# A change to a kernel

A Trainium2 kernel in Tile. Each change is traced through the code before it is run; then its result is given, and at the end why.

## The inputs

From the reference program:

~~~python
D_MODEL = 1024
BATCH = 1
SEQ = 1024
DEPTH = 1
PLE_DIM = 256
HEAD_DIM = 64
FOX_HEADS = 8
SB_HEADS = 8
FOX_WIDTH = FOX_HEADS * HEAD_DIM
SB_WIDTH = SB_HEADS * HEAD_DIM
D_FF = 2816
Q_BLOCK = 128
EPS = 1e-6
FORGET_BIAS_INIT = 2.0
IN_SIZES = (FOX_WIDTH, FOX_WIDTH, FOX_WIDTH, FOX_HEADS, SB_WIDTH, SB_WIDTH, SB_WIDTH, D_MODEL, D_MODEL)
IN_WIDTH = 3 * FOX_WIDTH + FOX_HEADS + 3 * SB_WIDTH + 2 * D_MODEL
kernel_name = "hybrid_fox_stickbreak_macaron_ple"
_drawn_inputs = setup_inputs
def setup_inputs(seed: int = 0) -> dict:
    key = jax.random.key(seed)
    ks = jax.random.split(key, 24)
    def w(k, shape, fan_in):
        return jax.random.normal(k, shape, jnp.float32) * (fan_in ** -0.5)
    def gain(k, shape):
        return 1.0 + 0.05 * jax.random.normal(k, shape, jnp.float32)
    L = DEPTH
    return {
        "x": jax.random.normal(ks[0], (BATCH, SEQ, D_MODEL), jnp.float32),
        "p": jax.random.normal(ks[1], (DEPTH, BATCH, SEQ, PLE_DIM), jnp.float32),
        "ffn1_norm": gain(ks[2], (L, D_MODEL)),
        "ffn1_w_gate": w(ks[3], (L, D_MODEL, D_FF), D_MODEL),
        "ffn1_w_up": w(ks[4], (L, D_MODEL, D_FF), D_MODEL),
        "ffn1_w_down": w(ks[5], (L, D_FF, D_MODEL), D_FF),
        "mix_norm": gain(ks[6], (L, D_MODEL)),
        "w_in": w(ks[7], (L, D_MODEL, IN_WIDTH), D_MODEL),
        "forget_bias": FORGET_BIAS_INIT + 0.1 * jax.random.normal(ks[8], (L, FOX_HEADS), jnp.float32),
        "q_norm": gain(ks[9], (L, HEAD_DIM)),
        "k_norm": gain(ks[10], (L, HEAD_DIM)),
        "w_branch_fox": w(ks[11], (L, FOX_WIDTH, D_MODEL), FOX_WIDTH),
        "w_branch_sb": w(ks[12], (L, SB_WIDTH, D_MODEL), SB_WIDTH),
        "w_out": w(ks[13], (L, D_MODEL, D_MODEL), D_MODEL),
        "ffn2_norm": gain(ks[14], (L, D_MODEL)),
        "ffn2_w_gate": w(ks[15], (L, D_MODEL, D_FF), D_MODEL),
        "ffn2_w_up": w(ks[16], (L, D_MODEL, D_FF), D_MODEL),
        "ffn2_w_down": w(ks[17], (L, D_FF, D_MODEL), D_FF),
        "ple_norm": gain(ks[18], (L, D_MODEL)),
        "w_ple_gate": w(ks[19], (L, D_MODEL, D_MODEL), D_MODEL),
        "w_ple_proj": w(ks[20], (L, PLE_DIM, D_MODEL), PLE_DIM),
    }
def setup_inputs(seed=0):
    import zlib
    import numpy as np
    out = dict(_drawn_inputs(seed))
    spreads = {}
    factors = {'ffn1_norm': 2.688,
     'forget_bias': 33.536,
     'q_norm': 7.221,
     'k_norm': 7.121,
     'ffn2_norm': 3.37,
     'ple_norm': 56.208}
    for name, (base, spread) in spreads.items():
        noise = np.random.default_rng([zlib.crc32(name.encode()), seed]).standard_normal(out[name].shape)
        drawn = base * np.exp(spread * noise) if base else spread * noise
        out[name] = __import__('jax').numpy.asarray(drawn.astype(out[name].dtype))
    for name, factor in factors.items():
        out[name] = (out[name] * factor).astype(out[name].dtype)
    return out
~~~

## The kernel

This version passes the check below. Parts that the changes do not touch are left out, as marked.

~~~python
from contextlib import ExitStack
from itertools import chain as seq, islice
import types
import concourse.bass as bass
import concourse.tile as tile
from concourse import mybir
from concourse._compat import with_exitstack
from concourse.masks import make_identity
F32 = mybir.dt.float32
F32R = mybir.dt.float32r
BF16 = mybir.dt.bfloat16
AF = mybir.ActivationFunctionType
ALU = mybir.AluOpType
AX = mybir.AxisListType
NOSYNC = mybir.DependencyInfo(mybir.DependencyClass.NoSync, mybir.DependencyReason.DATA)
P = 128
S = 1024
D = 1024
FF = 2816
KD = D // P
NT = S // P
NF = FF // 256
HD = 64
# ... lines 24 to 29 stand in the diff
SIZE = {"X": 4096, "H": 4096, "RAW": 1088, "WH": 1088, "WL": 1088, "T": 1024, "GF": 1024, "RN": 1024,
        "Q": 1024, "KH": 1024, "KL": 1024, "Y": 1088, "PT": 1024, "G": 1024}
FQ, FK, FV, FL, SQ, SK, SV, GFOX, GSB = 0, 512, 1024, 1536, 1544, 2056, 2568, 3080, 4104
@with_exitstack
def tile_hybrid_decoder_layer(
    ctx: ExitStack,
    tc: tile.TileContext,
    x, xt, p, ffn1_norm, ffn1_w_gate, ffn1_w_up, ffn1_w_down, mix_norm, w_in, forget_bias,
    q_norm, k_norm, w_branch_fox, w_branch_sb, w_out, ffn2_norm, ffn2_w_gate, ffn2_w_up,
    ffn2_w_down, ple_norm, w_ple_gate, w_ple_proj, out,
):
    nc = tc.nc
    cp = ctx.enter_context(tc.tile_pool(name="const", bufs=1))
    st = ctx.enter_context(tc.tile_pool(name="stats", bufs=4))
    sb = ctx.enter_context(tc.tile_pool(name="sb", bufs=2))
    pp = ctx.enter_context(tc.tile_pool(name="pp", bufs=2, space=bass.MemoryType.PSUM))
    dp = ctx.enter_context(tc.tile_pool(name="dram", bufs=1, space=bass.MemoryType.DRAM))
    uid = [0]
    def nm(s):
        uid[0] += 1
        return f"{s}_{uid[0]}"
    def slot(tag, shape, dt=F32):
        n = 1
        for d in shape[1:]:
            n *= d
        t = sb.tile([P, SIZE[tag]], dt, tag=tag, bufs=BUFS[tag], name=nm(tag))[0:shape[0], 0:n]
        if len(shape) == 2:
            return t
        names = "abcd"[:len(shape) - 1]
        return t.rearrange(f"p ({' '.join(names)}) -> p {' '.join(names)}", **dict(zip(names, shape[1:])))
    def stat(shape, tag, bufs=4):
        return st.tile(shape, F32, tag=tag, bufs=bufs, name=nm(tag))
    ring = [0, 0]
    def bank(tag):
        return pp.tile([P, 512], F32, tag=tag, bufs=PSUM[tag], name=nm("ps"))
    def ps1():
        ring[0] += 1
        return bank(("pt", "pf", "pt", "pf")[ring[0] % 4])
    def ps2():
        ring[1] += 1
        return bank(("sc", "sc", "sc", "av")[ring[1] % 4])
    last = {}
    manual = [False]
    def pe(ins):
        order("pe", ins)
    def order(key, ins):
        prev = last.get(key)
        if prev is not None and not manual[0]:
            tc.add_manual_dep(ins.ins, prev.ins.name, NOSYNC, reason="order")
        last[key] = ins
    def f(ap):
        return ap.bitcast(F32)
    def run(steps):
        for _ in steps:
            pass
    def weave(steps, side):
        done = 0
        for _ in steps:
# ... lines 88 to 91 left out
    def split(hi, lo, src, eng_hi, eng_lo, ordered=False):
        a = nc.scalar.copy(hi, src) if eng_hi is nc.scalar else eng_hi.tensor_copy(hi, src)
        b = eng_lo.tensor_sub(lo, src, f(hi))
        if ordered:
            order("act" if eng_hi is nc.scalar else "dve", a)
            order("dve", b)
# ... lines 98 to 102 left out
        for src in pieces:
# ... lines 104 to 107 left out
    def wsplit(raw, nk, n, tags=("WH", "WL"), eng_lo=nc.gpsimd):
        hi = whigh(raw, nk, n, tags[0])
        return hi, wlow(raw, hi, nk, n, tags[1], eng_lo)
    def whigh(raw, nk, n, tag):
        hi = slot(tag, [P, nk, n], F32R)
        order("wh", nc.scalar.copy(hi[:], raw[:]))
        return hi
    def wlow(raw, hi, nk, n, tag, eng_lo=nc.gpsimd):
        lo = slot(tag, [P, nk, n], F32R)
# ... lines 117 to 120 left out
        for part in parts:
# ... lines 122 to 125 left out
    def kp(w):
        return w.rearrange("(k p) n -> p k n", p=P)
# ... lines 128 to 141 left out
    gd = dp.tile([16, P, S], F32, name="gates")
    fd = dp.tile([NH, S], F32, name="forget_sums")
# ... lines 144 to 149 left out
        N = {"x": X, "g": gains[:, i, :], "h": {}}
# ... lines 151 to 157 left out
        z, ps = last["zero"], bank("av")
        for _ in range(n):
# ... lines 160 to 164 left out
    def squares(N, j, tag, eng=nc.vector):
# ... lines 166 to 175 left out
    def square(N, k, tag=None):
# ... lines 177 to 179 left out
    def fold(N, i=None):
# ... lines 181 to 187 left out
    def totals(N, ps, on_act=True):
# ... lines 189 to 197 left out
    def roots(N, on_act=True):
# ... lines 199 to 205 left out
    def repeat(N, on_act=True):
        dst, src = by_token(N["sum"][:, 1, :]), N["rs"][:].unsqueeze(2).broadcast_to([P, 4, P])
# ... lines 208 to 222 left out
    def low(N, j, eng=nc.vector):
# ... lines 224 to 227 left out
    def block_sums(out, g1, g2, tags, eng=nc.gpsimd):
# ... lines 229 to 236 left out
    def make_down(wdown, hid, chunks, scale, sum_tags):
# ... lines 238 to 265 left out
        def load_hid(c, i, held=None):
# ... lines 267 to 283 left out
        def prep(c, i, parts=(1, 0)):
            wt = D_[c, *((0, 0), (1, 0), ("t2",), ("t1",), (1, 1), (0, 1), (1, 0))[i]]
            for which in parts:
                k = 0
                for s in wt if which else A_.pop((c, i), ()):
                    k = operand(c, i, which, k, s)
            if parts == (1,):
                return
            if c + 1 < len(chunks):
                if i == 3:
                    wd_block(c + 1, 0, 0, ("WH", "WH"))
                    wd_block(c + 1, 1, 0, (("RAW", "RAW"), ("WL", "WL"))[(c + 1) % 2])
                elif i == 5:
                    wd_block(c + 1, 0, 1, ("T", "T"))
                    wd_block(c + 1, 1, 1, ("T", "T"))
# ... lines 299 to 301 left out
        def product(c, i, X):
            g = 0 if i in (0, 2, 5, 6) else 1
            fresh = i in (0, 1, 3)
            if fresh:
                groups[g] = [bank(t) for t in (("sc", "sc", "sc", "av"), ("pt", "pf", "pt", "pf"))[g]]
            act, wt = OP.pop((c, i))
            nk = chunks[c][1] - chunks[c][0]
            half, d = PR[i][2]
            def matmuls(t, between=None):
                n = 0
                for a, b in ((0, 0), (0, 1), (1, 0)):
                    for k in range(nk):
                        if n == 6 and between:
                            between()
                        pe(nc.tensor.matmul(groups[g][t][:], wt[:, b, k, t * P:(t + 1) * P], act[:, a, k, :], start=(fresh and n == 0), stop=(i in (6, 1, 4) and n == 3 * nk - 1), skip_group_check=True))
                        n += 1
            def evict(t):
                xs = X[half][:, 4 * d + t, :]
                if scale == 1.0:
                    nc.vector.tensor_add(xs, groups[g][t][:], xs)
                else:
                    nc.vector.scalar_tensor_tensor(xs, groups[g][t][:], scale, xs, ALU.mult, ALU.add)
            return matmuls, evict
        return types.SimpleNamespace(wd_block=wd_block, wd_sums=wd_sums, load_hid=load_hid, operand=operand, prep=prep, after=after, product=product, chunks=chunks)
    def ffn(N, wg, wu, wd, next_gain, resid, hid, tags, entry, tail):
        wsrc = [kp(w[0]) for w in (wg, wu)]
        wdown = wd[0].rearrange("(j k p) n -> k p j n", k=2, p=P)
        LA = 4
        nm_ = 2 * NF
        seqn = [(1, 5), (2, 5), (1, 6), (2, 6), (1, 7), (2, 7), (1, 3), (2, 3), (3, 1), (3, 2), (1, 4), (2, 4), (3, 6), (3, 5), (3, 7)]
# ... lines 332 to 336 left out
        B = {}
        W, hls, E = {}, {}, {}
# ... lines 339 to 342 left out
        def load(n):
            f0 = n // 2 * 256
            W[n] = {"r": [slot(t, [P, 4, 256]) for t in tags["raw"].get(n, (("WH", "WH"), ("KH", "KL"))[n % 2])]}
            for kh in range(2):
                nc.sync.dma_start(W[n]["r"][kh][:], wsrc[n % 2][:, 4 * kh:4 * kh + 4, f0:f0 + 256])
        def part(n, m):
            r = W[n]["r"]
            one, two = slice(0, P), slice(P, 256)
            if m in (6, 7):
                return W[n]["s"][:, 7 - m]
            return {1: r[0][:, :, one], 5: r[0][:, :, two], 2: r[1][:, :, one], 3: r[1][:, :, one], 4: r[1][:, :, two]}[m]
        def plain(f_, half, parts=(0, 1), out=True):
# ... lines 355 to 358 left out
            for kh in parts:
                hl, rb = hls[0, ((1, 2), (5, 4))[f_][kh]], B[("12", 3)[kh]] if half else N[0]["B"][kh]
# ... lines 361 to 370 left out
        def sums(n, eng=nc.gpsimd):
            W[n]["s"] = slot(tags["sum"].get(n, "RAW"), [P, 2, 4, P])
            a11, a21, a22, s3, s2 = part(n, 1), part(n, 5), part(n, 4), part(n, 7), part(n, 6)
            eng.tensor_sub(s3, a11, a21)
            eng.tensor_add(a21, a21, a22)
            eng.tensor_sub(s2, a21, a11)
        def last_sum(n, eng=nc.gpsimd):
            eng.tensor_sub(part(n, 2), part(n, 2), part(n, 6))
        def prep(n, m):
            if m == (6 if n == 3 else 1) and n > 2:
                sums(n, nc.vector if n == 3 else nc.gpsimd)
                if n == 3:
                    last_sum(n)
            k = turns["hl"]
            turns["hl"] += 1
            tag = tags["hl"][k] if k < len(tags["hl"]) else ("WL", "WL", "WL", "Q", "Q", "PT")[k % 6]
            hl = hls[n, m] = slot(tag, [P, 2, 4, P], F32R)
            split(hl[:, 0], hl[:, 1], part(n, m), nc.scalar, nc.vector)
            if m == 2 and n > 3:
                last_sum(n)
            if m == (4 if 0 < n < 3 else 3) and n + 2 < nm_:
                load(n + 2)
        bank_of = {}
        def product(n, m):
            key = (n, {1: "b", 6: "b", 7: "b", 4: "b", 2: "a", 5: "d", 3: "d"}[m])
            if m in (1, 2, 5):
                bank_of[key] = bank({"b": "sc", "a": "pt", "d": "pf"}[key[1]])
            ps = bank_of[key]
            first, final = m in (1, 2, 5), m in (4, 2, 3)
            hl = hls.pop((n, m))
            i = 0
            for a, b in ((0, 0), (1, 0), (0, 1)):
                for k in range(4):
                    pe(nc.tensor.matmul(ps[:], hl[:, a, k, :], rhs(m, b, k), start=(first and i == 0), stop=(final and i == 11), skip_group_check=True))
                    i += 1
            return ps
        def rhs(m, b, k):
            return right(B[m], b, k)
        def right(t, b, k):
            if isinstance(t, list):
                return t[b + k // 2 * 2][:, k % 2, :]
            return t[:, b, k, :]
        def evict(n, m, ps):
# ... lines 414 to 416 left out
            e1, e2 = E[n]
# ... lines 418 to 436 left out
            g1, g2 = E[n - 1]
            if m == 7:
                nc.vector.tensor_mul(g2[:, 1, :], g2[:, 1, :], e2[:, 1, :])
            elif m == 4:
                nc.vector.tensor_mul(g2[:, 0, :], g2[:, 0, :], ps[:])
                nc.sync.dma_start(hid[j, :, 1:3, :], g2[:])
            elif m == 3:
                nc.vector.tensor_mul(g1[:], g1[:], e1[:])
                nc.sync.dma_start(hid[j, :, 0, :], g1[:, 0, :])
        def hidden_sums(n, tags):
            j = n // 2
            block_sums(hid[j], *E[n - 1], tags)
            del E[n], E[n - 1]
        C = {}
        def wa(i):
            return N[1]["h"][i]
        def wb(i):
            return N[1]["h"][2 + i]
        def pair(m, b, i):
            return B[m][:, b, 2 * i:2 * i + 2, :]
# ... lines 457 to 459 left out
        def combo_a(i):
            if i == 0:
                B[1], B[2] = N[0]["B"]
                B[3] = [slot("T", [P, 2, 512], F32R) for _ in range(4)]
                B["12"] = slot("X", [P, 2, 4, 512], F32R)
            split(pair("12", 0, i), pair("12", 1, i), wa(i)[:], nc.scalar, nc.vector)
            split(B[3][2 * i][:], B[3][2 * i + 1][:], wb(i)[:], nc.scalar, nc.vector)
        def combo_t(i):
            if i == 0:
                B[5] = slot("H", [P, 2, 4, 512], F32R)
            t1 = C[i] = N[0]["h"][i]
            nc.vector.tensor_sub(t1[:], wa(i)[:], t1[:])
            nc.scalar.copy(pair(5, 0, i), t1[:])
        def combo_l(i):
            nc.vector.tensor_sub(pair(5, 1, i), C[i][:], f(pair(5, 0, i)))
        def combo_u(i):
            nc.vector.tensor_sub(wa(i)[:], wb(i)[:], wa(i)[:])
            nc.vector.tensor_sub(wb(i)[:], wb(i)[:], C[i][:])
        def combo_s(i, m):
            if i == 0:
                B[m] = slot("H" if m == 6 else "X", [P, 2, 4, 512], F32R)
            split(pair(m, 0, i), pair(m, 1, i), (wb(i) if m == 6 else wa(i))[:], nc.scalar, nc.vector)
        def combo_d(i):
            nc.vector.tensor_sub(wa(i)[:], f(pair(2, 0, i)), wb(i)[:])
            nc.vector.tensor_add(wa(i)[:], wa(i)[:], f(pair(2, 1, i)))
        def combo_e(i):
            if i == 0:
                B[4] = slot("X", [P, 2, 4, 512], F32R)
# ... lines 488 to 494 stand in the diff
            if i == 1 and t % 2:
                squares(a, t // 2, tags_[0][t // 2], nc.gpsimd)
            elif i == 4:
                if t == 1:
                    squares(a, 2, tags_[0][2])
                elif t > 1:
                    square(a, 4 + t, tags_[0][3] if t == 2 else None)
                if t == 2:
                    fold(a)
                elif t == 3:
                    fold(a, 0)
                    fold(a, 1)
            elif i == 5:
                if t == 0.5:
                    totals(a, bank("pt"))
                elif t == 1:
                    repeat(a)
                    squares(b, 2, tags_[1][0])
                elif t == 2:
                    spread(a, bank("pf"))
# ... lines 515 to 517 left out
                elif t == 3:
# ... lines 519 to 523 left out
            elif i == 6:
# ... lines 525 to 528 left out
                elif t == 1:
# ... lines 530 to 533 left out
                elif t == 2:
# ... lines 535 to 542 left out
        with tc.manual_schedule():
            entry(dict(m=combo_m, a=combo_a, t=combo_t, l=combo_l, u=combo_u, s=combo_s, load=load, prep=prep, sums=sums, last_sum=last_sum, plain=plain, silu=silu, product=product, evict=evict, norms=last_norms))
# ... lines 545 to 569 left out
            X = [slot("X", [P, KD, 512]) for _ in range(2)]
# ... lines 571 to 620 left out
    win = w_in[0]
    hT = []
    lfs = cp.tile([P, NT, NH], F32, name="log_f")
    NAT = (("WH", "WL"), ("WH", "WL"))
# ... lines 625 to 646 left out
    def weights(cell, ahead=2):
# ... lines 648 to 652 left out
    def v_out(cell, t, ps):
        v2 = cell["v"]
        src = ps.rearrange("p (h d) -> p h d", h=4)
# ... lines 656 to 658 left out
    def fetch(*cells):
        for c in cells:
            c["raw"] = wraw_load(*c["of"])
    def place(*cells):
        for c in cells:
            last["wh"] = last.get("high", last["wh"])
            c["w"] = wsplit(c.pop("raw"), *c["of"][1:], c["to"])
    def at(unit, *calls):
        cost, steps = unit
        def begun():
            for call, cells in calls:
                call(*cells)
            yield from steps
        return cost, begun()
    def v_units(col, extra, cell):
        n = 256 + extra
        add_load(cell, lambda: mix_nat([(col, col + n)], NAT))
        def unit(t):
            weights(cell)
            if t == 0:
                cell["v"] = slot("X", [P, NT, 4, P], F32R)
            ps = bank("pf")
            yield from nat_steps(ps, t, cell["w"], n, hT)
            v_out(cell, t, ps[:, :256])
            if extra:
                nc.vector.tensor_copy(lfs[:, t, :], ps[:, 256:264])
        return [(24 * 0.109, unit(t)) for t in range(NT)]
    def fox_cols(pair):
        return (FQ + pair * P, FQ + pair * P + P), (FK + pair * P, FK + pair * P + P)
    def fox_qk_units(pair, cell, col=None, vcell=None, sq_tag="PT"):
# ... lines 689 to 692 left out
        def unit(t):
# ... lines 694 to 704 left out
            src = ps[:, :256].rearrange("p (s h d) -> p s h d", s=2, h=2)
# ... lines 706 to 718 left out
    def fill_stacks(stacks, ps, cs, gain=None):
        Q, KH, KL = stacks
# ... lines 721 to 745 left out
    def sb_stack_units(head, out_cell):
        c0 = head * HD
        add_load(out_cell, lambda: wload([kp(win)[:, :, SQ + c0:SQ + c0 + HD], kp(win)[:, :, SK + c0:SK + c0 + HD]], KD, P))
        def unit(half):
            weights(out_cell)
            if half == 0:
                out_cell["st"] = new_stacks()
            ps = bank("pf")
            yield from feat_steps(ps, half, out_cell["w"])
            fill_stacks(out_cell["st"], ps, slice(half * 512, half * 512 + 512))
        return [(24 * 0.216, unit(0)), (24 * 0.216, unit(1))]
    def g_units(m, tags=None):
        cell = {}
        src = [kp(win)[:, :, GFOX + m * P:GFOX + m * P + P]]
        if tags:
            cell = stage(src, KD, P, tags)
        else:
            add_load(cell, lambda: wload(src, KD, P))
        def unit(half):
            ps = bank("pf")
            yield from feat_steps(ps, half, cell["w"] if tags else weights(cell))
            g = slot("PT", [P, 512])
            if m < KD:
                nc.vector.tensor_copy(g[:], ps[:])
            else:
                order("act", nc.scalar.activation(g[:], ps[:], AF.Sigmoid))
            nc.sync.dma_start(gd[m, :, half * 512:half * 512 + 512], g[:])
        units = [(24 * 0.216, unit(0)), (24 * 0.216, unit(1))]
        return (units, cell) if tags else units
    def forget_logs(wk):
        bB = stat([P, NH], "fbias", 1)
        nc.sync.dma_start(bB[:], forget_bias[0].partition_broadcast(P))
        y = lfs[:]
        nc.vector.tensor_add(y, y, bB[:].unsqueeze(1).broadcast_to([P, NT, NH]))
        y = lfs[:].rearrange("p a b -> p (a b)")
        e, d, s, s2, acc = (wk[:, i, :] for i in range(5))
        nc.scalar.activation(e, y, AF.Abs)
        nc.scalar.activation(e, e, AF.Exp, scale=-1.0)
        nc.vector.tensor_scalar(d, e, 2.0, None, ALU.add)
        nc.vector.reciprocal(d, d)
        nc.vector.tensor_mul(s, e, d)
        nc.vector.tensor_mul(s2, s, s)
        nc.vector.tensor_scalar(acc, s2, 2.0 / 17, 2.0 / 15, ALU.mult, ALU.add)
        for i in range(6, -1, -1):
            nc.vector.tensor_mul(acc, acc, s2)
            nc.vector.tensor_scalar(acc, acc, 2.0 / (2 * i + 1), None, ALU.add)
        nc.vector.tensor_mul(acc, acc, s)
        nc.vector.scalar_tensor_tensor(y, y, 0.0, acc, ALU.min, ALU.subtract)
        run = wk[:, 5, :].rearrange("p (a b) -> p a b", a=NT)
        nc.vector.tensor_copy(run[:, 0, :], lfs[:, 0, :])
        for i in range(1, NT):
# ... lines 797 to 813 stand in the diff
    def seg(n):
        return (1, n) if n <= 512 else (2, n // 2)
    def scan(*args):
        order("dve", nc.vector.tensor_tensor_scan(*args))
    def scores(step, fill, later=None):
        step["pr"] = []
        Q, KH, KL = step["st"]["st"]
        fox = step["fox"]
        for i in (2 * step["c"], 2 * step["c"] + 1):
            n = (i + 1) * P
            na, w = seg(n)
            d0 = n - P
            T = slot("T", [P, S])
            if fox:
# ... lines 828 to 830 left out
                nc.gpsimd.tensor_add(T[:, d0:n], fb[:, d0:n], mask_fox[:])
                nm_ = 0
            else:
                G = slot("GF", [P, S])
                R = slot("RN", [P, S])
            for a in range(na):
                c0, c1 = a * w, (a + 1) * w
                ps = bank("sc")
                q = Q[:, i * P:(i + 1) * P]
                pe(nc.tensor.matmul(ps[:, :w], q, KH[:, c0:c1], start=True, stop=False))
                pe(nc.tensor.matmul(ps[:, :w], q, KL[:, c0:c1], start=False, stop=True))
                if fox:
                    for x0, x1, add in ((c0, min(c1, d0), fb), (max(c0, d0), c1, T)):
                        if x0 < x1:
                            nc.vector.tensor_tensor_reduce(T[:, x0:x1], add[:, x0:x1], ps[:, x0 - c0:x1 - c0], -1.0, m[:, nm_ - 1:nm_] if nm_ else 3e38, ALU.add, ALU.min, m[:, nm_:nm_ + 1])
                            nm_ += 1
                else:
                    nc.scalar.activation(G[:, c0:c1], ps[:, :w], AF.Sigmoid, scale=-(HD ** -0.5))
                    nc.scalar.activation(T[:, c0:c1], ps[:, :w], AF.Sigmoid, scale=HD ** -0.5)
            if fox:
                nc.scalar.activation(T[:, :n], T[:, :n], AF.Exp, bias=m[:, nm_ - 1:nm_], scale=-1.0, accum_out=l[:])
                nc.vector.reciprocal(l[:], l[:])
                nc.gpsimd.tensor_mul(T[:, :n], T[:, :n], l[:].broadcast_to([P, n]))
            else:
                nc.gpsimd.affine_select(T[:, d0:n], T[:, d0:n], [[-1, P]], ALU.is_ge, 0.0, base=-1, channel_multiplier=1)
                cut = (i + 1) // 2 * P if i > 2 else 0
                def right(T=T, G=G, R=R, n=n, d0=d0, cut=cut):
                    z0 = max(d0, 1)
                    scan(R[:, z0 - 1:n - 1][:, ::-1], G[:, z0:n][:, ::-1], mask_sb[:, z0 - d0:P][:, ::-1], 1.0, ALU.mult, ALU.max)
                    if d0:
                        scan(R[:, cut:d0 - 1][:, ::-1], G[:, cut + 1:d0][:, ::-1], G[:, cut + 1:d0][:, ::-1], R[:, d0 - 1:d0], ALU.mult, ALU.bypass)
                    nc.gpsimd.tensor_mul(T[:, cut:n - 1], T[:, cut:n - 1], R[:, cut:n - 1])
                def left(T=T, G=G, R=R, cut=cut):
# ... lines 864 to 873 left out
    def apply(step, fill, later=()):
# ... lines 875 to 877 left out
        av = bank("av")
        pts = {}
        def transposes(kpair):
# ... lines 881 to 888 left out
            pt = slot("PT", [P, 2, 512], F32R)
# ... lines 890 to 895 left out
            pts[kpair] = pt
        def values(kpair):
            pt = pts[kpair]
            mm = []
            for kb in (2 * kpair, 2 * kpair + 1):
                for b in range(2):
                    c0 = (kb % 2) * 256
                    if kb < 2 * c + 1:
                        mm.append((av[:, 0:256], v2[:, kb, hd, :], pt[:, b, c0:c0 + 256]))
                    else:
                        mm.append((av[:, P:256], v2[:, kb, hd, :], pt[:, b, c0:c0 + P]))
            if kpair == c:
                mm = [mm[0], mm[2], mm[3], mm[1]]
            for i, (o, lh, r) in enumerate(mm):
                pe(nc.tensor.matmul(o, lh, r, start=(kpair == c and i == 0), stop=(kpair == 0 and i == 3)))
        def turn_and_scan(kpair):
            transposes(kpair)
            if later and kpair == c:
                later.pop(0)()
            fill()
# ... lines 916 to 919 left out
        for part in later:
            part()
        fill()
        values(0)
        Y = step["y"]
        hh = step["head"] % 2
        ys = Y["t"][hh * HD:(hh + 1) * HD, c * 256:(c + 1) * 256]
        nc.scalar.copy(ys, av[HD:P, :256])
        nc.vector.tensor_add(ys, av[0:HD, :256], ys)
        if hh == 1 and c == 3 and step["last"] is False:
            nc.sync.dma_start(yd[Y["idx"]], Y["t"][:])
    FOX_PAIRS = [2, 3, 0, 1]
    mx = {}
    def store_x(X, half):
        for j in range(4):
            nc.sync.dma_start(xd[half][:, 2 * j:2 * j + 2, :], X[half][:, 2 * j:2 * j + 2, :])
    def second_half(N, at, bank1, bank2, tags_):
        first, start, gap = at
        side = {first: [lambda: totals(N, bank1())], start - gap: [lambda: repeat(N)], start: [lambda: spread(N, bank2())]}
        for j in range(4):
            side.setdefault(start + gap * j, []).append(lambda j=j: scaled(N, j, tags_[j]))
            side.setdefault(start + gap * (j + 1), []).append(lambda j=j: high(N, j))
            side.setdefault(start + gap * (j + 2), []).append(lambda j=j: low(N, j))
        return side
    def mix_start():
# ... lines 945 to 951 stand in the diff
        def load_v(X):
            raws["v"] = [wraw_load(pieces[kh], 4, 256 + NH, "Y") for kh in range(2)]
        def split_v(X):
            mx["v"]["w"] = [wsplit(raws["v"][kh], 4, 256 + NH, NAT[kh]) for kh in range(2)]
        def load_qk(X):
            raws["qk"] = [wraw_load(pieces[2 + kh], 4, 256) for kh in range(2)]
        def end(X, N):
            hT.extend(halves(N))
# ... lines 960 to 969 stand in the diff
        qk = [mx["qk"]] + [{} for _ in range(3)]
        stacks = [{} for _ in range(16)]
        def fst(h, tag="pt"):
            return fox_stack_units(qk[h // 2], h % 2, stacks[h], tag)
        def sst(h):
            return sb_stack_units(h - 8, stacks[h])
        def run_all(units):
            for _, g in units:
                run(g)
        def mix(u, v):
            k = len(v) // len(u)
            r = []
            for i, a in enumerate(u):
# ... lines 983 to 1047 stand in the diff
                key = (x, 0, 4) if half and x in (2, 4, 6) else (x - 1, 3 if x in (2, 4, 6) else 2 + half, 0)
                TURNS[key] = (x, half)
        fbs = [{} for _ in range(8)]
        def load_fb(h):
            if h < 8:
                head = fox_pairs[h // 2] * 2 + h % 2
                fbs[h]["t"] = slot("GF", [P, S])
                nc.sync.dma_start(fbs[h]["t"][:], fd[head].partition_broadcast(P))
        load_fb(0)
        ys = {}
        prev = None
        for h in range(16):
            fox = h < 8
            if h % 2 == 0:
                idx = fox_pairs[h // 2] if fox else 4 + (h - 8) // 2
                ys[h // 2] = {"t": slot("Y", [P, S]), "idx": idx}
            head = ys[h // 2]["idx"] % 4 * 2 + h % 2
            v = (vf1, vf0, vs0, vs1)[h // 4]
            load_fb(h + 1)
            total = sum(u[0] for u in fill[h])
            state = [0.0 if h else 1.0, 0.0]
            gens = [u[1] for u in fill[h]]
            def take(last=False):
                state[0] += total / 22
                while gens and (last or state[1] < state[0]):
                    cost = next(gens[0], None)
                    if cost is None:
                        gens.pop(0)
                    else:
                        state[1] += cost
            for c in range(4):
                y0, y1 = Y_AT.get((h, c), ((), ()))
                split_y(*y0)
                load_y(*y1)
                step = {"fox": fox, "c": c, "head": head, "st": stacks[h], "v": v, "y": ys[h // 2], "last": h == 15}
                if fox:
                    step["fb"] = fbs[h]
                later = []
                calls = [0]
                def take_and_turn():
                    take()
                    if (h, c, calls[0]) in TURNS:
                        x, half = TURNS[h, c, calls[0]]
                        run(fst(x, "sc" if calls[0] else "av")[half][1])
                    calls[0] += 1
# ... lines 1093 to 1100 stand in the diff
        apply(prev, lambda: run(islice(rest, 10)))
        run(rest)
        yt = ys[7]["t"]
        for half in range(2):
            cs = slice(half * 512, half * 512 + 512)
            split(yT[1][0][:, 3, cs], yT[1][1][:, 3, cs], yt[:, cs], nc.scalar, nc.vector)
    yT = []
    A = []
    Y_AT = {(14, 0): ((), range(4)), (14, 3): ((0, 1), ()), (15, 0): ((2, 3), (4, 5, 6)), (15, 1): ((4, 5), ()), (15, 2): ((6,), ())}
    Y_ = {}
# ... lines 1111 to 1115 left out
    def split_y(*ks):
        for k in ks:
            g, i = divmod(k, 4)
            if i == 0:
                yT.append((slot("H", [P, 4, S], F32R), slot("H", [P, 4, S], F32R)))
            hi, lo = yT[g]
            split(hi[:, i, :], lo[:, i, :], Y_["t"][:, i, :], nc.scalar, nc.vector, True)
    def branch_steps(ps, g, m, half, w):
        i = 0
        for k in range(4):
            for a, b in ((0, 0), (0, 1), (1, 0)):
                pe(nc.tensor.matmul(ps[:], w[a][:, k, :], yT[g][b][:, k, half * 512:half * 512 + 512], start=(i == 0), stop=(i == 11)))
                i += 1
# ... lines 1129 to 1135 stand in the diff
        for m in range(6):
            add_load(cells[m], lambda m=m: wload([kp(w_branch_fox[0])[:, :, m * P:(m + 1) * P]], 4, P))
        def unit(m, half):
            if half == 0:
                A.append(slot(("Q", "KH", "KL", "Y", "GF", "RN")[m], [P, S]))
            a = A[m]
            ps = bank("pf")
            yield from branch_steps(ps, 0, m, half, weights(cells[m]))
            gated(a[:, half * 512:half * 512 + 512], ps, 0, m, half)
        return [(12 * 0.216, unit(m, half)) for m in range(6) for half in range(2)]
    X = [slot("X", [P, KD, 512]) for _ in range(2)]
    N = []
    def first_entry(F):
# ... lines 1149 to 1151 left out
        raw = {"p": [slot("T", [P, S]) for _ in range(2)], "w": [slot("Q", [P, D]) for _ in range(2)]}
        src = {"p": kp(p), "w": kp(w_ple_proj[0])}
        op = {"p": slot("H", [P, 2, 2, S], F32R), "w": slot("H", [P, 2, 2, D], F32R)}
        outs = {}
        def load_p(a, k):
            nc.sync.dma_start(raw[a][k][:], src[a][:, k, :])
        def split_p(a, k, h, eng_lo):
            cs = slice(h * 512, h * 512 + 512)
            split(op[a][:, 0, k, cs], op[a][:, 1, k, cs], raw[a][k][:, cs], nc.scalar, eng_lo)
        def project(units, ring):
            banks = [ring() for _ in units]
            i = 0
            for k in range(2):
                for a, b in ((0, 0), (1, 0), (0, 1)):
                    for ps, (m, h) in zip(banks, units):
                        pe(nc.tensor.matmul(ps[:], op["w"][:, b, k, m * P:(m + 1) * P], op["p"][:, a, k, h * 512:h * 512 + 512], start=(i == 0), stop=(i == 5)))
                    i += 1
            for ps, (m, h) in zip(banks, units):
                if m not in outs:
                    outs[m] = slot(("T", "T", "RAW", "RAW", "Y", "Y", "T", "T")[m], [P, S])
                if (m + h) % 2:
                    nc.vector.tensor_copy(outs[m][:, h * 512:h * 512 + 512], ps[:])
                else:
                    nc.scalar.copy(outs[m][:, h * 512:h * 512 + 512], ps[:])
# ... lines 1176 to 1274 left out
        ps = F["product"](1, 1)
# ... lines 1276 to 1278 left out
        ps = F["product"](1, 2)
        F["evict"](1, 2, ps)
        F["t"](1)
        ps = F["product"](2, 1)
# ... lines 1283 to 1287 left out
        ps = F["product"](2, 2)
# ... lines 1289 to 1302 left out
    X, N = ffn(N, ffn1_w_gate, ffn1_w_up, ffn1_w_down, 1, x, ad[0], tags, first_entry, mix_start())
# ... lines 1304 to 1353 left out
    N = []
    NORM_TAGS = (("PT", "WL", "WL", "WL"), ("GF", "RN", "PT", "PT"), ("GF", "RN", "WH", "PT"))
    def second_entry(F):
# ... lines 1357 to 1365 left out
        for i in range(7):
# ... lines 1367 to 1370 left out
            matmuls, evict = oproj.product(0, i, Xm)
# ... lines 1372 to 1428 left out
    def ple_low(d, q):
        hi = pl["w"][d, q]
# ... lines 1431 to 1454 left out
    def ple_start():
        def end(X_, N_):
# ... lines 1457 to 1459 left out
            side = second_half(N_[1], (28, 48, 7), ps2, ps2, ("PT", "PT", "PT", "Q"))
# ... lines 1461 to 1467 left out
    X, hT = [], []
    tail = ple_start()
# ... lines 1470 to 1477 left out
def kernel(**inputs):
# ... lines 1479 to 1485 left out
    for name in _INS:
# ... lines 1487 to 1491 left out
        elif name in ("ffn1_norm", "mix_norm", "ffn2_norm", "ple_norm"):
# ... lines 1493 to 1495 left out
        args.append(nc.dram_tensor(f"in_{name}_dram", a.shape, _mybir.dt.from_np(a.dtype), kind="ExternalInput").ap())
    for i, (shape, dtype) in enumerate(_OUTS):
        dt = _mybir.dt.from_np(_np.dtype(dtype))
        args.append(nc.dram_tensor(f"out_{i}_dram", shape, dt, kind="ExternalOutput").ap())
# ... lines 1500 to 1504 left out
~~~

## The check

Each version is built for the chip and then run in the instruction-level simulator with its race detector on. The run must end, and the outputs must be finite and agree with the reference within bounds. A version can fail by a data race, a semaphore race, a deadlock, NaN or inf, wrong values, a read of memory that it has not written, or a refusal by the build. The simulator fills memory that was never written with NaN and refuses most reads of bytes that still belong to an earlier tile. Tile gives a tile its slot at its first write; tiles of one tag take their slots in the order in which the code first writes them, while other ready work may be reordered; a deadlock over slots is found when the kernel is built.

## Change 1, to the kernel above

~~~diff
--- before.py
+++ after.py
@@ -24,6 +24,7 @@
 NH = 8
 EPS = 1e-6
 BIG = 1e30
+NG = 6
 PSUM = {"sc": 3, "pt": 2, "av": 1, "pf": 2}
 BUFS = {"X": 2, "H": 4, "RAW": 2, "WH": 3, "WL": 3, "T": 4, "GF": 3, "RN": 3,
         "Q": 2, "KH": 2, "KL": 2, "Y": 2, "PT": 3, "G": 1}
@@ -488,7 +489,7 @@
             split(pair(4, 0, i), pair(4, 1, i), wa(i)[:], nc.scalar, nc.vector)
         down = make_down(wdown, hid, [(0, 4), (4, 7), (7, 11)], 0.5, ("Y", "PT"))
         nxt = []
-        def last_norms(i, t, own, tags_=(("PT", "RN", "GF", "RN"), ("GF", "RN", "KH", "KL"), ("PT", "PT", "KH", "KL"))):
+        def last_norms(i, t, own, tags_=(("PT", "RN", "GF", "RN"), ("GF", "RN", "KH", "KL"), tail.get("h", ("PT", "PT", "KH", "KL")))):
             if i == 0:
                 return
             a, b = own
@@ -797,17 +798,17 @@
             nc.vector.tensor_add(run[:, i, :], run[:, i - 1, :], lfs[:, i, :])
         return run
     def forget_sums(run):
-        to = slot("GF", [P, 2, P])
+        to = slot("WL", [P, 2, P])
         tri, ones = to[:, 0, :], to[:, 1, :]
         nc.gpsimd.memset(ones, 1.0)
         nc.gpsimd.affine_select(tri, ones, [[1, P]], ALU.is_ge, 0.0, base=0, channel_multiplier=-1)
-        ps = [bank("sc"), bank("sc")]
+        ps = [bank("av"), bank("pt")]
         for i in range(NT):
             o = ps[i // 4][0:NH, (i % 4) * P:(i % 4 + 1) * P]
             if i:
                 pe(nc.tensor.matmul(o, run[:, i - 1, :], ones, start=True, stop=False))
             pe(nc.tensor.matmul(o, lfs[:, i, :], tri, start=(i == 0), stop=True))
-        fs = slot("PT", [NH, 2, 512])
+        fs = slot("Y", [NH, 2, 512])
         for i in range(2):
             nc.scalar.activation(fs[:, i, :], ps[i][0:NH, :], AF.Copy, scale=-1.0)
         nc.sync.dma_start(fd[:], fs[:].rearrange("p a b -> p (a b)"))
@@ -945,7 +946,7 @@
         mx["v"], mx["qk"] = {}, {}
         mx["u1"] = v_units(FV + 256, NH, mx["v"])
         tags = (("T", "GF"), ("T", "Y"))
-        mx["u2"], _ = fox_qk_units(FOX_PAIRS[0], mx["qk"], sq_tag="KH")
+        mx["u2"], _ = fox_qk_units(FOX_PAIRS[0], mx["qk"], sq_tag="G")
         q0 = FOX_PAIRS[0] * P
         pieces = [[kp(win)[:, 4 * kh:4 * kh + 4, a:a + n] for a, n in cols] for cols in (((FV + 256, 256 + NH),), ((FQ + q0, P), (FK + q0, P))) for kh in range(2)]
         raws = {}
@@ -960,10 +961,160 @@
             store_x(X, 1)
             for cell in loads[:1]:
                 cell[1] = None
-            side = second_half(N[1], (38, 80, 15), lambda: bank("pt"), lambda: bank("pt"), ("PT", "PT", "PT", "Q"))
+            side = second_half(N[1], (38, 80, 15), lambda: bank("pt"), lambda: bank("pt"), ("PT", "PT", "KH", "KH"))
             side[48] = [lambda: mx["qk"].update(w=[wsplit(raws["qk"][kh], 4, 256, tags[kh]) for kh in range(2)])]
             weave(seq(*[g for _, g in mx["u1"][:4] + mx["u2"][:4]]), side)
-        return {3: [load_v], 4: [split_v], 5: [lambda X: store_x(X, 0)], 6: [load_qk], "end": end}
+            gate_pass(N)
+        return {3: [load_v], 4: [split_v], 5: [lambda X: store_x(X, 0)], 6: [load_qk], "h": ("Q", "Q", "PT", "KL"), "end": end}
+    def gate_pass(N):
+        last_n = NG - 1
+        seqn = [(0, 1), (0, 2), (1, 1), (1, 2), (0, 5), (1, 5), (0, 6), (1, 6), (0, 7), (1, 7), (0, 3), (0, 4), (1, 3), (1, 4), (2, 1), (2, 2), (2, 6), (2, 5), (2, 7)]
+        for n in range(3, last_n):
+            seqn += [(n, 1), (n - 1, 4), (n, 2), (n - 1, 3), (n, 6), (n, 5), (n, 7)]
+        n = last_n
+        seqn += [(n, 1), (n - 1, 4), (n, 6), (n, 5), (n, 7), (n, 4), (n - 1, 3), (n, 2), (n, 3)]
+        src = kp(win)
+        W, hls, E, B, C, banks = {}, {}, {}, {}, {}, {}
+        turn_ = [0]
+        def load(n):
+            c0 = GFOX + n * 256
+            W[n] = {"r": [slot(("KL", "RAW")[n % 2], [P, 4, 256]) for _ in range(2)], "left": 7}
+            for kh in range(2):
+                nc.sync.dma_start(W[n]["r"][kh][:], src[:, 4 * kh:4 * kh + 4, c0:c0 + 256])
+        def part(n, m):
+            r = W[n]["r"]
+            one, two = slice(0, P), slice(P, 256)
+            if m in (6, 7):
+                return W[n]["s"][:, 7 - m]
+            return {1: r[0][:, :, one], 5: r[0][:, :, two], 2: r[1][:, :, one], 3: r[1][:, :, one], 4: r[1][:, :, two]}[m]
+        def sums(n):
+            W[n]["s"] = slot("Y", [P, 2, 4, P])
+            a11, a21, a22, s3, s2 = part(n, 1), part(n, 5), part(n, 4), part(n, 7), part(n, 6)
+            nc.gpsimd.tensor_sub(s3, a11, a21)
+            nc.gpsimd.tensor_add(a21, a21, a22)
+            nc.gpsimd.tensor_sub(s2, a21, a11)
+        def prep(n, m):
+            tag = ("WL", "WL", "WL", "WH", "WH", "WH")[turn_[0] % 6]
+            turn_[0] += 1
+            hl = hls[n, m] = slot(tag, [P, 2, 4, P], F32R)
+            split(hl[:, 0], hl[:, 1], part(n, m), nc.scalar, nc.vector)
+            if m == 1:
+                sums(n)
+            if m == 2:
+                nc.gpsimd.tensor_sub(part(n, 2), part(n, 2), part(n, 6))
+            W[n]["left"] -= 1
+            if W[n]["left"] == 0 and n + 2 < NG:
+                load(n + 2)
+        def right(m, b, k):
+            if m in (1, 2, 3):
+                return hT[m // 3][b][:, 4 * (m > 1) + k, :]
+            t = B[m]
+            return t[b + k // 2 * 2][:, k % 2, :] if isinstance(t, list) else t[:, b, k, :]
+        def product(n, m):
+            key = (n, {1: "b", 6: "b", 7: "b", 4: "b", 2: "a", 5: "d", 3: "d"}[m])
+            if m in (1, 2, 5):
+                banks[key] = bank({"b": "sc", "a": "pt", "d": "pf"}[key[1]])
+            ps, hl, i = banks[key], hls.pop((n, m)), 0
+            for a, b in ((0, 0), (1, 0), (0, 1)):
+                for k in range(4):
+                    pe(nc.tensor.matmul(ps[:], hl[:, a, k, :], right(m, b, k), start=(m in (1, 2, 5) and i == 0), stop=(m in (4, 2, 3) and i == 11), skip_group_check=True))
+                    i += 1
+            return ps
+        def evict(n, m, ps):
+            if m == 1:
+                E[n] = [slot(t, [P, 2, 512]) for t in (("PT", "G"), ("PT", "PT"))[n % 2]]
+            e1, e2 = E[n]
+            if m == 1:
+                nc.scalar.copy(e1[:, 0, :], ps[:])
+            elif m == 6:
+                nc.scalar.copy(e1[:, 1, :], ps[:])
+            elif m == 7:
+                nc.scalar.copy(e2[:, 1, :], ps[:])
+                nc.vector.tensor_add(e2[:, 1, :], e2[:, 1, :], banks[n, "d"][:])
+                nc.scalar.activation(e2[:, 1, :], e2[:, 1, :], AF.Sigmoid)
+            elif m == 4:
+                nc.scalar.activation(e2[:, 0, :], ps[:], AF.Sigmoid)
+                nc.sync.dma_start(gd[2 * n + 1].rearrange("p (h n) -> p h n", h=2), e2[:])
+            elif m != 5:
+                c = 0 if m == 2 else 1
+                nc.vector.tensor_add(e1[:, c, :], e1[:, c, :], ps[:])
+                nc.scalar.activation(e1[:, c, :], e1[:, c, :], AF.Sigmoid)
+                W[n]["e1"] = W[n].get("e1", 0) + 1
+                if W[n]["e1"] == 2:
+                    nc.sync.dma_start(gd[2 * n].rearrange("p (h n) -> p h n", h=2), e1[:])
+        def home(m):
+            if m == 5:
+                B[m] = slot("X", [P, 2, 4, 512], F32R)
+            else:
+                B[m] = [slot(t, [P, 2, 512], F32R) for t in {6: ("T", "T", "T", "T"), 7: ("GF", "GF", "RN", "GF"), 4: ("Q", "Q", "KH", "KH")}[m]]
+        def pair(m, b, i):
+            t = B[m]
+            return t[2 * i + b][:] if isinstance(t, list) else t[:, b, 2 * i:2 * i + 2, :]
+        def wa(i):
+            return N[1]["h"][i]
+        def wb(i):
+            return N[1]["h"][2 + i]
+        def t1(i):
+            if i == 0:
+                home(5)
+            c = C[i] = N[0]["h"][i]
+            nc.vector.tensor_sub(c[:], wa(i)[:], c[:])
+            nc.scalar.copy(pair(5, 0, i), c[:])
+        def l1(i):
+            nc.vector.tensor_sub(pair(5, 1, i), C[i][:], f(pair(5, 0, i)))
+        def t23(i):
+            nc.vector.tensor_sub(wa(i)[:], wb(i)[:], wa(i)[:])
+            nc.vector.tensor_sub(wb(i)[:], wb(i)[:], C[i][:])
+        def s(i, m, w):
+            if m not in B:
+                home(m)
+            split(pair(m, 0, i), pair(m, 1, i), w(i)[:], nc.scalar, nc.vector)
+        def t4(i):
+            hi, lo = (hT[0][b][:, 4 + 2 * i:6 + 2 * i, :] for b in range(2))
+            nc.vector.tensor_sub(wa(i)[:], f(hi), wb(i)[:])
+            nc.vector.tensor_add(wa(i)[:], wa(i)[:], f(lo))
+        units = [g for _, g in mx["u1"][4:] + mx["u2"][4:]]
+        load(0)
+        prep(0, 1)
+        t1(0)
+        t1(1)
+        run(units[0])
+        load(1)
+        l1(0)
+        l1(1)
+        run(units[1])
+        prep(0, 2)
+        t23(0)
+        t23(1)
+        run(units[2])
+        prep(1, 1)
+        s(0, 6, wb)
+        run(units[3])
+        mx["sums"] = forget_logs(slot("WH", [P, 6, NT * NH]))
+        s(0, 7, wa)
+        run(units[4])
+        prep(1, 2)
+        t4(0)
+        run(units[5])
+        run(units[6])
+        prep(0, 5)
+        run(units[7])
+        s(1, 6, wb)
+        s(1, 7, wa)
+        t4(1)
+        LA = 4
+        done = {(0, 1), (0, 2), (1, 1), (1, 2), (0, 5)}
+        for q, (n, m) in enumerate(seqn):
+            evict(n, m, product(n, m))
+            if q == 1:
+                s(0, 4, wa)
+                s(1, 4, wa)
+            for x in seqn[q:q + LA + 1]:
+                if x not in done:
+                    done.add(x)
+                    prep(*x)
+            if q == 12:
+                forget_sums(mx["sums"])
     def attention():
         fox_pairs = FOX_PAIRS
         vf1, vf0, vs0, vs1 = mx["v"], {}, {}, {}
@@ -983,65 +1134,49 @@
                 r.append(a)
                 r += v[i * k:(i + 1) * k if i < len(u) - 1 else len(v)]
             return r
-        u1, u2 = mx["u1"], mx["u2"]
-        wk = slot("KL", [P, 6, NT * NH])
-        run_all(u1[4:])
-        sums = forget_logs(wk)
         OWN = ("G", "GF")
-        g0, g0w = g_units(0, ("T", "T"))
         c1, c1w = fox_qk_units(fox_pairs[1], qk[1], FV, vf0)
-        g1, g1w = g_units(1, OWN)
+        ga, gaw = g_units(2 * NG, OWN)
         uq, uqw = fox_qk_units(fox_pairs[2], qk[2])
-        g2, g2w = g_units(2, NAT[0])
-        g3, g3w = g_units(3, OWN)
+        gb, gbw = g_units(2 * NG + 1, OWN)
         c2, c2w = fox_qk_units(fox_pairs[3], qk[3], SV, vs0)
-        g4, g4w = g_units(4, OWN)
-        g5, g5w = g_units(5, NAT[0])
-        fetch(g0w, c1w[0])
-        run_all(u2[4:])
-        forget_sums(sums)
-        place(g0w, c1w[0])
-        fetch(c1w[1], c1w[2])
+        gc, gcw = g_units(2 * NG + 2, OWN)
+        fetch(c1w[0], c1w[1])
+        place(c1w[0], c1w[1])
+        fetch(c1w[2])
+        place(c1w[2])
+        fetch(c1w[3])
+        place(c1w[3])
         fs = fst(0)
-        run_all([fs[0], g0[0], fs[1]])
-        place(c1w[1], c1w[2])
-        fetch(c1w[3])
-        run_all(g0[1:])
-        place(c1w[3])
-        c1[5] = at(c1[5], (fetch, [g1w]))
-        c1[6] = at(c1[6], (place, [g1w]))
-        g1[0] = at(g1[0], (fetch, uqw))
-        g1[1] = at(g1[1], (place, uqw))
-        uq[1] = at(uq[1], (fetch, [g2w]))
-        uq[3] = at(uq[3], (place, [g2w]))
-        uq[6] = at(uq[6], (fetch, [g3w]))
-        g2[0] = at(g2[0], (place, [g3w]), (fetch, c2w[:1]))
-        g2[1] = at(g2[1], (place, c2w[:1]), (fetch, c2w[1:3]))
-        g3[0] = at(g3[0], (place, c2w[1:3]), (fetch, c2w[3:]))
-        c2[5] = at(c2[5], (fetch, [g4w]))
-        c2[6] = at(c2[6], (place, [g4w]))
-        fill = [c1[:4], c1[4:], g1 + uq[:4], uq[4:] + g2, g3 + c2[:4], c2[4:]]
-        u, g6 = sst(8), g_units(6)
-        g4[0] = at(g4[0], (fetch, [g5w]))
-        g4[1] = at(g4[1], (place, [g5w]))
-        g5[0] = at(g5[0], (weights, (stacks[8], 1)))
-        fill += [g4 + g5, u + g6[:1]]
-        u, g7 = sst(9), g_units(7)
-        fill.append(u + g6[1:] + g7)
-        u, uv, g8 = sst(10), v_units(SV + 256, 0, vs1), g_units(8)
-        fill.append(u + g8[:1] + uv[:5])
-        u, g9 = sst(11), g_units(9)
-        fill.append(uv[5:] + u + g8[1:] + g9[:1])
-        u, g10 = sst(12), g_units(10)
-        fill.append(u + g9[1:] + g10)
-        u, g11, g12 = sst(13), g_units(11), g_units(12)
-        fill.append(u + g11 + g12[:1])
-        u, g13 = sst(14), g_units(13)
-        fill.append(u + g12[1:] + g13)
-        u, g14, g15 = sst(15), g_units(14), g_units(15)
-        fill.append([u[0], g14[0], g15[0], u[1], g14[1]])
+        run_all([fs[0], c1[0], fs[1], c1[1]])
+        c1[5] = at(c1[5], (fetch, [gaw]))
+        c1[6] = at(c1[6], (place, [gaw]))
+        ga[0] = at(ga[0], (fetch, uqw))
+        ga[1] = at(ga[1], (place, uqw))
+        uq[3] = at(uq[3], (fetch, [gbw]))
+        uq[5] = at(uq[5], (place, [gbw]), (fetch, c2w[:1]))
+        uq[7] = at(uq[7], (place, c2w[:1]))
+        gb[0] = at(gb[0], (fetch, c2w[1:3]))
+        gb[1] = at(gb[1], (place, c2w[1:3]), (fetch, c2w[3:]))
+        c2[0] = at(c2[0], (place, c2w[3:]))
+        c2[5] = at(c2[5], (fetch, [gcw]))
+        c2[6] = at(c2[6], (place, [gcw]))
+        u8 = sst(8)
+        gc[1] = at(gc[1], (weights, (stacks[8], 1)))
+        fill = [c1[2:5], c1[5:], ga + uq[:2], uq[2:], gb + c2[:3], c2[3:], gc, u8]
+        u9, uv = sst(9), v_units(SV + 256, 0, vs1)
+        fill.append(u9 + uv[:2])
+        fill.append(sst(10) + uv[2:4])
+        fill.append(sst(11) + uv[4:6])
+        fill.append(uv[6:] + sst(12))
+        u, gs_ = sst(13), [g_units(m) for m in range(2 * NG + 3, 2 * KD)]
+        gs_ = [x for g in gs_ for x in g]
+        n = (len(gs_) + 2) // 3
+        fill.append(u + gs_[:n])
+        fill.append(sst(14) + gs_[n:2 * n])
+        fill.append(sst(15) + gs_[2 * n:])
         fox_branch = fox_branch_units()
-        fill.append(g15[1:] + fox_branch[:8])
+        fill.append(fox_branch[:8])
         TURNS = {}
         for x in range(1, 8):
             for half in range(2):
@@ -1093,8 +1228,6 @@
                 scores(step, take_and_turn, later if prev is not None else None)
                 if prev is not None:
                     apply(prev, take_and_turn, later)
-                if (h, c) == (4, 0):
-                    place(c2w[3])
                 prev = step
             take(True)
         rest = seq(*[g for _, g in fox_branch[8:]])
@@ -1129,7 +1262,6 @@
                 yield 0.216
     def gated(dst, ps, gate, m, half):
         nc.sync.dma_start(dst, gd[gate * KD + m, :, half * 512:half * 512 + 512])
-        order("act", nc.scalar.activation(dst, dst, AF.Sigmoid))
         nc.vector.tensor_mul(dst, dst, ps[:])
     def fox_branch_units():
         cells = [{} for _ in range(6)]
~~~

### Trace

1. The hunks in order.
- `NG = 6` is added; no `BUFS` or `PSUM` count changes.
- `last_norms` takes its third tag set from `tail.get("h", ...)`; the mixer gives Q, Q, PT, KL.
- `forget_sums` moves `to` GF→WL, `fs` PT→Y, and its banks to av and pt.
- The first q/k squares move to G (one buffer).
- The second-half norm tiles become PT, PT, KH, KH. `end` calls the new `gate_pass`, a seven-product multiply over X, T, GF, RN, Q, KH, KL, RAW, WL, WH, Y, PT, G and banks sc, pt, pf.
- `attention` loses the early work and re-deals `fill`, `fetch` and `place`.
- `place(c2w[3])` leaves the head loop.
- `gated` loses its Sigmoid.

2. Algebra. For n, `a11`=r[0] first 128 columns, `a21`=r[0] second, A12=r[1] first, `a22`=r[1] second. `sums` gives S3=a11-a21, S1=a21+a22 in place, S2=S1-a11. `prep(n,2)` splits A12 and then subtracts S2, so part 3 is S4. In every sequence (n,1) is prepared before (n,2), and (n,2) before (n,3), the last group (5,1)…(5,2),(5,3) included. On the right, `t1` forms B12-B11, `t23` forms T3=B22-B12 and T2=B22-T1, and `t4` forms B21-T2, which is the negated T4. `s(0,7,wa)` stands before `t4(0)` and `s(1,7,wa)` before `t4(1)`, so T3 is split before it is overwritten.

3. Accumulation. Bank "b" takes P1, P6, P7, P4; "d" takes P5, P3; "a" takes P2. `evict` copies P1 at m=1, U2 at 6, U3 at 7 and adds P5 from "d". Is P3 ever in "d" by then? For n=0 the order is (0,5),(0,7),(0,3); for n=5 it is (5,5),(5,7),(5,3). No. Rows: C11 = P1+P2, C12 = U2+P5+P3, C21 = U3+P4, C22 = U3+P5, the right identities. Only the first product on each bank has start, and the Trainium skill's PSUM page allows a synchronised read in the middle of a group. Each vector add has one PSUM input, which is legal.

4. Gate cover. `gd[2*n]` and `gd[2*n+1]` for n=0..5 fill 0..11 with sigmoids. `g_units` is called for 12, 13, 14 and `range(15,16)`; all are ≥ `KD`, so each stores a sigmoid. All 16 rows are written in sigmoid form, which answers the Sigmoid taken out of `gated`. Consumers in left-out lines cannot be seen.

5. PSUM slots. sc: b(0), b(1), then b(2) at (2,1) after (0,4),(1,4); b(n) overlaps only b(n-1) later. Three suffice. pf: d(0), d(1), d(2) after (0,3),(1,3); d(5) opens while d(4) waits for (4,3), two. `forget_sums` at q=12 asks for av and one pt, whose "a" banks are read at once after (n,2). It closes.

6. Output slots. E[0]=PT,G; E[1]=PT,PT. At q=0 PT holds wa(0), wa(1) and e1(0): three. q=1 emits `s(0,4,wa)` and `s(1,4,wa)`, the last readers of wa, and only then does q=2 open E[1]. E[2] opens at q=14, after (0,3) at q=10 and (0,4) at q=11 issue the stores of E[0]. E[3] follows (1,3),(1,4); E[4] follows (2,4),(2,3); E[5] shares PT with e1(4) only, three in all.

7. Operand slots. T: q/k high weights hold two until units[7]; `s(0,6,wb)` first-writes two, `s(1,6,wb)` the other two after units[7]. GF: one weight plus two, then the third after units[7]. Q: `C` tiles die at `t23`, before the first write of B[4]. KH: wb dies at `t4(1)` and `s(1,6)`, before `s(1,4)` in the code. X: v holds one; B[5] gets the other once `store_x(X, 1)` and the `scaled(N[1], j)` calls of `second_half` have read it. KL: only h[0] and h[1] of the first half are read later, and they lie in Q, so load(0) takes both KL slots legally.

8. WL overlap. `split_v` put the v weights in WH, WL twice, read until units[3]. `prep(0, 1)` takes the third WL, yet `prep(0, 2)` stands before units[2] and needs another. Does this lock? Its writer waits for units[3]; units[2] and units[3] ask for no later WL, and product(0,2) follows units[7] on PE. `split` is called without `ordered`, so it joins no "act" or "dve" chain. Ready unit work can pass it and free the slot. It would lock only if this code ran under a fixed program order; `manual_schedule` covers `entry`, while the lines that call `end` are left out.

9. Y overlap. The q/k low weight holds one Y until units[7], `sums(0)` the other, and `sums(1)` is emitted before units[3]. The same reasoning: units[4..7] do not read `sums(1)`, no later Y is needed by them, and its first dependent product follows units[7] on PE. `sums(2)` then takes the slot freed after prep(0,7), and `fs` the one freed after prep(1,7). No cycle.

10. WH and WL rotation. `run` inside `wk` holds one WH until q=12, leaving two. Prep 5, (1,5), takes the slot of prep 3, freed by the product at q=3, and its own product is q=5. Prep 11 takes that of prep 9 after q=9. At q=12 `to` needs a WL after preps 12, 13, 14; product 12, (1,3), is already emitted and frees one, and the sums' matmuls come next on PE. Closed.

11. Raw weights. load(2) follows prep(0,4), index 11; (2,1) is index 14. load(3) follows (1,4), index 13; (3,1) is index 19. load(4) follows index 22, and (4,1) is index 26. load(5) follows (3,3), index 29, and (5,1) is index 33. Each `W[n]` exists before use. The last row written to `lfs` is in units[3], before `forget_logs`.

12. Attention. `fill` has eight entries, then six by single appends plus sst(15), then the branch: indices 0..15. `sst(h+1)` lies in fill[h], and v for heads 12–15 ends in fill[11]. TURNS for x=4 fires at (3,3,0), after about 17 of 22 takes; of the six units in fill[3] more than four are then done, and uq[0..3] is what half 0 needs. x=2 has c1[:5] from head 0. v's X in fill[8] comes after u9, two thirds into head 8, past the apply of head 7 in (8,0). `c2w[3:]` is fetched in gb[1] and placed in c2[0] before its steps.

13. Weighing. No wrong value, unwritten read or illegal operand was found. The riskiest new access is `prep(0, 2)` taking WL while the v weights hold two; the unchained `split` and the PE order through units[3] close it if reordering is free there. The remaining risk is a slot deadlock if `end` sits in the fixed-order region, then unseen tag uses. The forecast is a pass.

Verdict before the run: it passes the check (chance of passing: 66 in 100).

### Result

The version passed the check. It also gave the right result on a Trainium2 chip.

## Why change 1 passed

A near version deadlocked:

~~~text
DeadlockException: Deadlock detected!
Tile PT_673_5529 (needed by I-5531, InstTensorCopy from kernel.py::1028) is waiting for a slot of tag 'PT' of pool 'sb' (bufs=3); all of that tag's slots are held by PT_617_4990, PT_618_5009, PT_668_5495.
If the tiles on a line above must be live at the same time, raise bufs= for their tag or give some of them another tag.
  line 1632, in kernel: with _tile.TileContext(nc) as tc:
~~~

From that version to this one:

~~~diff
--- before.py
+++ after.py
@@ -1036,5 +1036,5 @@
                 nc.scalar.activation(e2[:, 0, :], ps[:], AF.Sigmoid)
                 nc.sync.dma_start(gd[2 * n + 1].rearrange("p (h n) -> p h n", h=2), e2[:])
-            else:
+            elif m != 5:
                 c = 0 if m == 2 else 1
                 nc.vector.tensor_add(e1[:, c, :], e1[:, c, :], ps[:])
@@ -1107,5 +1107,5 @@
         for q, (n, m) in enumerate(seqn):
             evict(n, m, product(n, m))
-            if q == 2:
+            if q == 1:
                 s(0, 4, wa)
                 s(1, 4, wa)
~~~

The tightest place is tag PT, `bufs=3`. `second_half` puts `h[0]` and `h[1]`, read as `wa(0)` and `wa(1)`, in two PT tiles; `E[0]`, `("PT", "G")`, takes the third. At q=2, (1,1), `E[1]`, `("PT", "PT")`, needs a fourth.

Here `if q == 1:` puts the last readers, `s(0, 4, wa)` and `s(1, 4, wa)`, before that write, so two slots come free.

The near version had `if q == 2:`, and `evict` runs before that test, so `nc.scalar.copy(e1[:, 0, :], ps[:])` came first. Its message fits: by the hunk's line numbers, line 1028 is that copy. `PT_673` waits there while `PT_617`, `PT_618` and `PT_668` hold the slots. Counting `nm` calls from e1(0) as `PT_668` (G 669, bank 670, the operand of (1,5) 671, bank 672) makes `PT_673` e1(1); the other two holders fit the two wa tiles. The rule, that a tile keeps its slot until its last reader is done, comes from the Tile rules and the message. Why the later splits did not pass the copy is not printed; both start with a scalar copy, so a kept scalar order is likely.

The other line, `elif m != 5:`, is about values. With `else`, (0,5) at q=4 would add to `e1[:, 1, :]` before (0,6) writes it, and the second count would store the tile before (0,3). That is not run.

The trace in hindsight. Step 6 decided it: it counts three PT tiles and says the wa readers at q=1 come before E[1] at q=2, the order the near version broke. Step 8 is a guess: "Ready unit work can pass it" was not shown, and in the near run the later splits did not pass the waiting copy. Its other ground, that units[3] reads the weights on PE, is compatible with a kept scalar order, but `v_out` is partly left out. Step 13 ranks that WL place above PT, though PT is where the near version stopped. The pass settles that the WL and Y overlaps of steps 8 and 9 do not deadlock. Step 12's "about 17 of 22 takes" rests partly on left-out lines.

To carry over. When a new pass reuses a full tag for its output tiles, compare, in code order, the last reader of each tile already in that tag with the first write that needs its slot, including whether an `evict` call precedes an `if q == ...` block in the same loop trip.
